# First normalisation stage: ScalarE start-up and the order of its squares over the token tiles

A Trainium2 kernel in raw Bass, reviewed for correctness before it was run.

## The reference

~~~python
import math
import jax, jax.numpy as jnp
from jax import lax
import numpy as np
D_MODEL = 1024
BATCH = 1
SEQ = 1024
DEPTH = 1
DEC_BATCH = 8
DEC_SEQ = 4
PAST_LEN = 8192
PAGE_SIZE = 128
GLA_WIDTH = D_MODEL // 2
S5_WIDTH = D_MODEL - GLA_WIDTH
GLA_HEADS = 4
GLA_DV = GLA_WIDTH // GLA_HEADS
GLA_DK = GLA_DV // 2
GLA_RANK = 16
GLA_TAU = 16.0
GLA_CHUNK = 64
S5_GROUP_CH = 16
S5_GROUPS = S5_WIDTH // S5_GROUP_CH
S5_STATE = 64
PEER_KEYS = 128
PEER_EXPERTS = PEER_KEYS * PEER_KEYS
PEER_HEADS = 8
PEER_DQ = 256
PEER_TOPK = 16
PEER_BLOCK = 128
EPS = 1e-6
SPLIT_SIZES = (GLA_HEADS * GLA_DK, GLA_HEADS * GLA_DK, GLA_WIDTH, GLA_WIDTH, GLA_RANK, S5_WIDTH)
IN_COLS = sum(SPLIT_SIZES)
SPLIT_POINTS = tuple(int(v) for v in np.cumsum(SPLIT_SIZES)[:-1])
kernel_name = 'hymba_gla_s5_peer_step'
def rmsnorm(x, gain):
    xf = x.astype(jnp.float32)
    y = xf * lax.rsqrt(jnp.mean(xf * xf, axis=-1, keepdims=True) + EPS)
    return (y * gain.astype(jnp.float32)).astype(x.dtype)
def gla_mixer(q, k, v, log_a, s0):
    f32 = jnp.float32
    B, L, H, _ = q.shape
    C = math.gcd(L, GLA_CHUNK)
    n = L // C
    def to_chunks(t):
        return t.astype(f32).reshape(B, n, C, H, t.shape[-1]).transpose(1, 0, 3, 2, 4)
    qc, kc, vc, ac = map(to_chunks, (q * (GLA_DK ** -0.5), k, v, log_a))
    causal = jnp.tril(jnp.ones((C, C), dtype=bool))[:, :, None]
    def step(S, inp):
        qb, kb, vb, ab = inp
        b = jnp.cumsum(ab, axis=2)
        o_inter = jnp.einsum('bhcd,bhde->bhce', qb * jnp.exp(b), S)
        diff = b[:, :, :, None, :] - b[:, :, None, :, :]
        decay = jnp.exp(jnp.where(causal, diff, -jnp.inf))
        scores = jnp.einsum('bhid,bhijd,bhjd->bhij', qb, decay, kb)
        o = o_inter + jnp.einsum('bhij,bhje->bhie', scores, vb)
        b_last = b[:, :, -1:, :]
        S_new = jnp.exp(b_last[:, :, 0, :])[..., None] * S + jnp.einsum(
            'bhcd,bhce->bhde', kb * jnp.exp(b_last - b), vb)
        return S_new, o
    S_fin, o = lax.scan(step, s0.astype(f32), (qc, kc, vc, ac))
    o = o.transpose(1, 0, 3, 2, 4).reshape(B, L, H, vc.shape[-1])
    return o, S_fin
def s5_mixer(u, s_re, s_im, lam_re, lam_im, log_dt, b_re, b_im, c_re, c_im, d_skip):
    f32 = jnp.float32
    Bsz, L, _ = u.shape
    ug = u.astype(f32).reshape(Bsz, L, S5_GROUPS, S5_GROUP_CH)
    dt = jnp.exp(log_dt.astype(f32))[:, None]
    lr, li = lam_re.astype(f32), lam_im.astype(f32)
    mag = jnp.exp(lr * dt)
    ab_re, ab_im = mag * jnp.cos(li * dt), mag * jnp.sin(li * dt)
    den = lr * lr + li * li
    nr, ni = ab_re - 1.0, ab_im
    f_re = (nr * lr + ni * li) / den
    f_im = (ni * lr - nr * li) / den
    br, bi = b_re.astype(f32), b_im.astype(f32)
    bb_re = f_re[..., None] * br - f_im[..., None] * bi
    bb_im = f_re[..., None] * bi + f_im[..., None] * br
    bu_re = jnp.einsum('blgc,gpc->blgp', ug, bb_re)
    bu_im = jnp.einsum('blgc,gpc->blgp', ug, bb_im)
    sr, si = s_re.astype(f32), s_im.astype(f32)
    bu_re = bu_re.at[:, 0].add(ab_re * sr - ab_im * si)
    bu_im = bu_im.at[:, 0].add(ab_re * si + ab_im * sr)
    a_re = jnp.broadcast_to(ab_re, bu_re.shape)
    a_im = jnp.broadcast_to(ab_im, bu_im.shape)
    def combine(e1, e2):
        a1r, a1i, b1r, b1i = e1
        a2r, a2i, b2r, b2i = e2
        return (a1r * a2r - a1i * a2i,
                a1r * a2i + a1i * a2r,
                a2r * b1r - a2i * b1i + b2r,
                a2r * b1i + a2i * b1r + b2i)
    _, _, h_re, h_im = lax.associative_scan(combine, (a_re, a_im, bu_re, bu_im), axis=1)
    y = (jnp.einsum('blgp,gcp->blgc', h_re, c_re.astype(f32))
         - jnp.einsum('blgp,gcp->blgc', h_im, c_im.astype(f32)))
    y = y + d_skip.astype(f32).reshape(S5_GROUPS, S5_GROUP_CH) * ug
    return y.reshape(Bsz, L, S5_WIDTH), h_re[:, -1], h_im[:, -1]
def peer_ffn(h, w_query, sub_keys, expert_u, expert_v):
    f32 = jnp.float32
    Bsz, L, D = h.shape
    T = Bsz * L
    ht = h.reshape(T, D)
    q = (ht @ w_query).reshape(T, PEER_HEADS, 2, PEER_DQ // 2)
    s = jnp.einsum('thpd,hpnd->thpn', q, sub_keys).astype(f32)
    top_s, top_i = lax.top_k(s, PEER_TOPK)
    cand_s = top_s[:, :, 0, :, None] + top_s[:, :, 1, None, :]
    cand_i = top_i[:, :, 0, :, None] * PEER_KEYS + top_i[:, :, 1, None, :]
    cand_s = cand_s.reshape(T, PEER_HEADS, PEER_TOPK * PEER_TOPK)
    cand_i = cand_i.reshape(T, PEER_HEADS, PEER_TOPK * PEER_TOPK)
    fin_s, pos = lax.top_k(cand_s, PEER_TOPK)
    fin_i = jnp.take_along_axis(cand_i, pos, axis=-1)
    gate = jax.nn.softmax(fin_s, axis=-1)
    idx = fin_i.reshape(T, PEER_HEADS * PEER_TOPK)
    gate = gate.reshape(T, PEER_HEADS * PEER_TOPK).astype(h.dtype)
    pad = (-T) % PEER_BLOCK
    nb = (T + pad) // PEER_BLOCK
    xb = jnp.pad(ht, ((0, pad), (0, 0))).reshape(nb, PEER_BLOCK, D)
    ib = jnp.pad(idx, ((0, pad), (0, 0))).reshape(nb, PEER_BLOCK, -1)
    gb = jnp.pad(gate, ((0, pad), (0, 0))).reshape(nb, PEER_BLOCK, -1)
    def block(args):
        xk, ik, gk = args
        act = jax.nn.gelu(jnp.einsum('tkd,td->tk', expert_u[ik], xk))
        return jnp.einsum('tk,tkd->td', gk * act, expert_v[ik])
    out = lax.map(block, (xb, ib, gb))
    return out.reshape(nb * PEER_BLOCK, D)[:T].reshape(Bsz, L, D)
def decoder_layer(x, s_gla, s_re, s_im, norm1, w_in, w_a2, b_a2, gla_norm,
                  lam_re, lam_im, log_dt, b_re, b_im, c_re, c_im, d_skip,
                  w_glu, b_glu, w_out, norm2, peer_wq, peer_keys, peer_u, peer_v):
    Bsz, L, _ = x.shape
    h = rmsnorm(x, norm1)
    proj = h @ w_in
    q, k, v, g, a_lr, u = jnp.split(proj, SPLIT_POINTS, axis=-1)
    log_a = jax.nn.log_sigmoid((a_lr @ w_a2 + b_a2).astype(jnp.float32)) / GLA_TAU
    q = q.reshape(Bsz, L, GLA_HEADS, GLA_DK)
    k = k.reshape(Bsz, L, GLA_HEADS, GLA_DK)
    v = v.reshape(Bsz, L, GLA_HEADS, GLA_DV)
    log_a = log_a.reshape(Bsz, L, GLA_HEADS, GLA_DK)
    o_gla, s_gla_new = gla_mixer(q, k, v, log_a, s_gla)
    o_gla = rmsnorm(o_gla.astype(x.dtype), gla_norm).reshape(Bsz, L, GLA_WIDTH) * jax.nn.silu(g)
    y_s5, sre_new, sim_new = s5_mixer(u, s_re, s_im, lam_re, lam_im, log_dt,
                                      b_re, b_im, c_re, c_im, d_skip)
    z = jax.nn.gelu(y_s5.astype(x.dtype))
    o_s5 = z * jax.nn.sigmoid(z @ w_glu + b_glu)
    x = x + jnp.concatenate([o_gla, o_s5], axis=-1) @ w_out
    x = x + peer_ffn(rmsnorm(x, norm2), peer_wq, peer_keys, peer_u, peer_v)
    return (x, s_gla_new.astype(s_gla.dtype), sre_new.astype(s_re.dtype), sim_new.astype(s_im.dtype))
def setup_inputs(seed: int = 0) -> dict:
    key = jax.random.key(seed)
    ks = iter(jax.random.split(key, 40))
    f32 = jnp.float32
    def nrm(shape, scale):
        return scale * jax.random.normal(next(ks), shape, f32)
    Ld = DEPTH
    n_idx = jnp.arange(S5_STATE, dtype=f32)
    return {
        'x_prompt': nrm((BATCH, SEQ, D_MODEL), 1.0),
        'x_sample': nrm((DEC_BATCH, DEC_SEQ, D_MODEL), 1.0),
        'state_gla': nrm((Ld, DEC_BATCH, GLA_HEADS, GLA_DK, GLA_DV), 4.0),
        'state_s5_re': nrm((Ld, DEC_BATCH, S5_GROUPS, S5_STATE), 1.0),
        'state_s5_im': nrm((Ld, DEC_BATCH, S5_GROUPS, S5_STATE), 1.0),
        'norm1': 1.0 + nrm((Ld, D_MODEL), 0.02),
        'w_in': nrm((Ld, D_MODEL, IN_COLS), D_MODEL ** -0.5),
        'w_a2': nrm((Ld, GLA_RANK, GLA_HEADS * GLA_DK), GLA_RANK ** -0.5),
        'b_a2': 2.0 + nrm((Ld, GLA_HEADS * GLA_DK), 0.1),
        'gla_norm': 1.0 + nrm((Ld, GLA_HEADS, GLA_DV), 0.02),
        's5_lam_re': -0.5 + nrm((Ld, S5_GROUPS, S5_STATE), 0.01),
        's5_lam_im': math.pi * n_idx + nrm((Ld, S5_GROUPS, S5_STATE), 0.01),
        's5_log_dt': jax.random.uniform(next(ks), (Ld, S5_GROUPS), f32, math.log(1e-3), math.log(1e-1)),
        's5_b_re': nrm((Ld, S5_GROUPS, S5_STATE, S5_GROUP_CH), (2 * S5_GROUP_CH) ** -0.5),
        's5_b_im': nrm((Ld, S5_GROUPS, S5_STATE, S5_GROUP_CH), (2 * S5_GROUP_CH) ** -0.5),
        's5_c_re': nrm((Ld, S5_GROUPS, S5_GROUP_CH, S5_STATE), (2 * S5_STATE) ** -0.5),
        's5_c_im': nrm((Ld, S5_GROUPS, S5_GROUP_CH, S5_STATE), (2 * S5_STATE) ** -0.5),
        's5_d': nrm((Ld, S5_WIDTH), 1.0),
        'w_glu': nrm((Ld, S5_WIDTH, S5_WIDTH), S5_WIDTH ** -0.5),
        'b_glu': nrm((Ld, S5_WIDTH), 0.02),
        'w_out': nrm((Ld, D_MODEL, D_MODEL), D_MODEL ** -0.5),
        'norm2': 1.0 + nrm((Ld, D_MODEL), 0.02),
        'peer_wq': nrm((Ld, D_MODEL, PEER_HEADS * PEER_DQ), D_MODEL ** -0.5),
        'peer_keys': nrm((Ld, PEER_HEADS, 2, PEER_KEYS, PEER_DQ // 2), (PEER_DQ // 2) ** -0.5),
        'peer_u': nrm((Ld, PEER_EXPERTS, D_MODEL), D_MODEL ** -0.5),
        'peer_v': nrm((Ld, PEER_EXPERTS, D_MODEL), PEER_HEADS ** -0.5),
        'final_norm': 1.0 + nrm((D_MODEL,), 0.02),
    }
def reference(x_prompt, x_sample, state_gla, state_s5_re, state_s5_im, norm1, w_in, w_a2, b_a2,
              gla_norm, s5_lam_re, s5_lam_im, s5_log_dt, s5_b_re, s5_b_im, s5_c_re, s5_c_im, s5_d,
              w_glu, b_glu, w_out, norm2, peer_wq, peer_keys, peer_u, peer_v, final_norm):
    xp, xs = x_prompt, x_sample
    gp, rp, ip, gs, rs, is_ = [], [], [], [], [], []
    for l in range(DEPTH):
        params = (norm1[l], w_in[l], w_a2[l], b_a2[l], gla_norm[l], s5_lam_re[l], s5_lam_im[l],
                  s5_log_dt[l], s5_b_re[l], s5_b_im[l], s5_c_re[l], s5_c_im[l], s5_d[l],
                  w_glu[l], b_glu[l], w_out[l], norm2[l], peer_wq[l], peer_keys[l], peer_u[l], peer_v[l])
        zg = jnp.zeros((xp.shape[0], GLA_HEADS, GLA_DK, GLA_DV), xp.dtype)
        zs = jnp.zeros((xp.shape[0], S5_GROUPS, S5_STATE), xp.dtype)
        xp, g_new, r_new, i_new = decoder_layer(xp, zg, zs, zs, *params)
        gp.append(g_new); rp.append(r_new); ip.append(i_new)
        xs, g_new, r_new, i_new = decoder_layer(xs, state_gla[l], state_s5_re[l], state_s5_im[l], *params)
        gs.append(g_new); rs.append(r_new); is_.append(i_new)
    y_prompt = rmsnorm(xp, final_norm)
    y_sample = rmsnorm(xs, final_norm)
    return (y_prompt, y_sample, jnp.stack(gp), jnp.stack(rp), jnp.stack(ip),
            jnp.stack(gs), jnp.stack(rs), jnp.stack(is_))
_drawn_inputs = setup_inputs
def setup_inputs(seed=0):
    import zlib
    import numpy as np
    out = dict(_drawn_inputs(seed))
    spreads = {}
    factors = {'gla_norm': 9.349,
     's5_lam_re': 47.456,
     'b_glu': 73.714,
     'final_norm': 21.918,
     'norm2': 11.021}
    for name, (base, spread) in spreads.items():
        noise = np.random.default_rng([zlib.crc32(name.encode()), seed]).standard_normal(out[name].shape)
        drawn = base * np.exp(spread * noise) if base else spread * noise
        out[name] = __import__('jax').numpy.asarray(drawn.astype(out[name].dtype))
    for name, factor in factors.items():
        out[name] = (out[name] * factor).astype(out[name].dtype)
    return out
~~~

## The kernel before

This version passed the check below.

Parts that the change does not touch are left out, as marked.

~~~python
import math
from contextlib import ExitStack
import concourse.bass as bass
from concourse import mybir
ALU = mybir.AluOpType
ACT = mybir.ActivationFunctionType
AX = mybir.AxisListType
F32 = mybir.dt.float32
F32R = mybir.dt.float32r
I32 = mybir.dt.int32
U32 = mybir.dt.uint32
P = 128
D = 1024
KD = D // P
SEQ = 1024
NSEQ, SLEN = 8, 4
TS = NSEQ * SLEN
T = SEQ + TS
NTP = SEQ // P
NT = NTP + 1
NW = T // 3
H, DK, DV = 4, 64, 128
GC = 64
RANK = 16
TAU = 16.0
G, GCH, ST = 32, 16, 64
GP = G // 2
SC = 8
NM = SEQ // SC
NMS = NM + NSEQ
W4 = 512
EPS = 1e-6
NK = 128
PH = 8
TOPK = 16
NE = NK * NK
NSEL = PH * TOPK
QC, KC, VC, GTC, AC, UC = 0, 256, 512, 1024, 1536, 1552
def rows(t):
    return P if t < NTP else TS
LIVE_SEMS = []
def new_sem(nc, name):
    LIVE_SEMS.append(nc.alloc_semaphore(name))
    return LIVE_SEMS[-1]
def clear_sems(nc):
    nc.clear_and_free_semaphores(LIVE_SEMS)
    LIVE_SEMS.clear()
    nc.all_engine_barrier()
class Count:
    def __init__(self, sem):
        self.sem, self.n = sem, 0
    def up(self, k=1):
        self.n += k
        return self.n
TWO_PI = (6.28125, 0.0019350051879882812, 3.0199159819567e-07)
ROUND = 1.5 * 2 ** 23
class Zones:
    def __init__(self, ctx, nc, sizes):
        self.room = {}
        for name, n in sizes:
            self.room[name] = ctx.enter_context(nc.sbuf_tensor("zone_" + name, [P, n], F32))
    def view(self, name, pattern, start=0, parts=P, **dims):
        n = math.prod(dims.values())
        return self.room[name][0:parts, start:start + n].rearrange(f"p ({pattern}) -> p {pattern}", **dims)
OUTER = (("o_b", 4 * T),)
KEPT = (("qk", 4 * T), ("v", NT * W4), ("g", GP * 2 * (SC + 1) * GCH), ("s_all", 4 * T))
INNER = (("la", G * P), ("u", 2 * GP * NMS), ("z_t", 4 * T))
NPAR, NPAR_C = 2, 2
CA = G * GCH // P
class Shapes:
    def __init__(self, ctx, nc):
        def sb(name, shape):
            return ctx.enter_context(nc.sbuf_tensor("sh_" + name, shape, F32))
        self.ident = sb("ident", [P, P])
        self.mask = sb("mask", [P, P])
        self.mask_s = sb("mask_s", [TS, TS])
        self.seq_col = sb("seq_col", [P, NSEQ, TS])
        self.seq_row = sb("seq_row", [TS, NSEQ])
        self.keep = sb("keep", [P, T])
        self.ident_ready, self.keep_ready = new_sem(nc, "sh_ident_ready"), new_sem(nc, "sh_keep_ready")
        self.zeroed, self.shaped, self.filled = new_sem(nc, "sh_zeroed"), new_sem(nc, "sh_shaped"), new_sem(nc, "sh_filled")
    def identity(self, nc, pool):
        nc.gpsimd.memset(self.ident[:], 0.0).then_inc(self.zeroed, 1)
        pool.wait_ge(self.zeroed, 1)
        nc.gpsimd.affine_select(out=self.ident[:], in_=self.ident[:], compare_op=ALU.not_equal, fill=1.0, base=0,
                                pattern=[[-1, P]], channel_multiplier=1).then_inc(self.ident_ready, 1)
    def build(self, nc, pool):
        def select(ap, op, fill, base, pattern, mul):
            return nc.gpsimd.affine_select(out=ap, in_=ap, compare_op=op, fill=fill, base=base,
                                           pattern=pattern, channel_multiplier=mul)
        sc = self.seq_col[:]
        for x in (self.mask, self.mask_s, self.seq_col, self.seq_row, self.keep):
            nc.gpsimd.memset(x[:], 1.0).then_inc(self.filled, 1)
        pool.wait_ge(self.filled, 5)
        nc.gpsimd.memset(self.keep[:, 0:SEQ:GC], 0.0).then_inc(self.keep_ready, 1)
        nc.gpsimd.memset(self.keep[:, SEQ:T:SLEN], 0.0).then_inc(self.keep_ready, 1)
        select(self.mask[:], ALU.is_ge, 0.0, 0, [[1, P]], -1).then_inc(self.shaped, 1)
        select(self.mask_s[:], ALU.is_ge, 0.0, 0, [[1, TS]], -1).then_inc(self.shaped, 1)
        select(sc, ALU.is_ge, 0.0, 0, [[-SLEN, NSEQ], [1, TS]], 0).then_inc(self.shaped, 1)
        select(self.seq_row[:], ALU.is_ge, 0.0, 0, [[-SLEN, NSEQ]], 1).then_inc(self.shaped, 1)
        pool.wait_ge(self.shaped, 4)
        select(self.mask[:, GC:P], ALU.is_ge, 0.0, -GC, [[0, GC]], 1).then_inc(self.shaped, 1)
        select(self.mask_s[:].rearrange("p (s j) -> p s j", j=SLEN), ALU.is_ge, 0.0, 0,
               [[-SLEN, NSEQ], [0, SLEN]], 1).then_inc(self.shaped, 1)
        select(sc, ALU.is_ge, 0.0, SLEN - 1, [[SLEN, NSEQ], [-1, TS]], 0).then_inc(self.shaped, 1)
        select(self.seq_row[:], ALU.is_ge, 0.0, SLEN - 1, [[SLEN, NSEQ]], -1).then_inc(self.shaped, 1)
class Params:
    def __init__(self, ctx, nc):
        def sb(name, shape):
            return ctx.enter_context(nc.sbuf_tensor("s5_" + name, shape, F32))
        self.lam = sb("lam", [P, 2, GP])
        self.ldt = sb("ldt", [P, GP])
        self.bin = sb("bin", [P, 2, GP, GCH])
        self.cin = sb("cin", [P, 2, CA, ST])
        self.dd = sb("dd", [GCH, G])
        self.loaded, self.c_loaded = new_sem(nc, "s5_params_loaded"), new_sem(nc, "s5_c_loaded")
    def load_rows(self, queue, A, rows, loaded):
        lam, ldt, dd = rows
        for i, n in enumerate(("s5_lam_re", "s5_lam_im")):
            queue.dma_start(lam[:, i], A[n][0].rearrange("(q h) p -> q (h p)", h=2)).then_inc(loaded, 16)
        queue.dma_start(ldt[:], A["s5_log_dt"][0].rearrange("(q h) -> q h", h=2)).then_inc(loaded, 16)
        queue.dma_start(dd[:], A["s5_d"][0].rearrange("(g c) -> g c", c=GCH)).then_inc(loaded, 16)
    def load(self, queue, A):
        for i, n in enumerate(("s5_b_re", "s5_b_im")):
            queue.dma_start(self.bin[:, i], A[n][0].rearrange("(q h) p c -> (h p) q c", h=2)).then_inc(self.loaded, 16)
        for i, n in enumerate(("s5_c_re", "s5_c_im")):
            queue.dma_start(self.cin[:, i], A[n][0].rearrange("(a g) c p -> (g c) a p", a=CA)).then_inc(self.c_loaded, 16)
def norm1(nc, A, tiles, gain, h_t, params, weights):
    with ExitStack() as ctx:
        def sb(name, shape, dt=F32):
            return ctx.enter_context(nc.sbuf_tensor("n1_" + name, shape, dt))
        def sem(name):
            return new_sem(nc, "n1_" + name)
        x_sb = [sb(f"x{t}", [P, D]) for t in range(NT)]
        hn_sb = [sb(f"hn{b}", [P, D]) for b in range(2)]
        sq = sb("sq", [P, D])
        ss = sb("ss", [P, NT])
        rinv = sb("rinv", [P, NT])
        rstd = sb("rstd", [P, NT])
        gain_sb = sb("gain", [P, KD])
        grow = sb("grow", [KD, P])
        lam_r, ldt_r, dd_r = sb("lam_r", [GP, 2, P]), sb("ldt_r", [GP, 2]), sb("dd_r", [G, GCH])
        ldt_w = sb("ldt_w", [GP, 2, ST])
        ident = sb("ident", [P, P])
        tp = [ctx.enter_context(nc.psum_tensor(f"n1_tp{b}", [P, KD // 2, P], F32)) for b in range(4)]
        tg = ctx.enter_context(nc.psum_tensor("n1_tg", [P, KD], F32))
        tq = ctx.enter_context(nc.psum_tensor("n1_tq", [P, 3 * GP + G], F32))
        x_loaded = [sem(f"x_loaded{t}") for t in range(NT)]
        gain_loaded = sem("gain_loaded")
        ident_zero, ident_ready = sem("ident_zero"), sem("ident_ready")
        gain_turned, gain_ready = sem("gain_turned"), sem("gain_ready")
        sums, means, stds, normed = sem("sums"), sem("means"), sem("stds"), sem("normed")
        minv = sem("minv")
        turned, stored = sem("turned"), sem("stored")
        rows_loaded, widened, rows_turned = sem("rows_loaded"), sem("widened"), sem("rows_turned")
        block = ctx.enter_context(nc.Block())
        @block.sync
        def _(sp):
            for t in range(NT):
                sp.dma_start(x_sb[t][0:rows(t), :], tiles[t]).then_inc(x_loaded[t], 16)
                if t == 0:
                    sp.dma_start(grow[:], gain.rearrange("(k p) -> k p", p=P)).then_inc(gain_loaded, 16)
            params.load_rows(sp, A, (lam_r, ldt_r, dd_r), rows_loaded)
            for buf, src, loaded in weights:
                sp.dma_start(buf, src).then_inc(loaded, 16)
            params.load(sp, A)
        @block.gpsimd
        def _(pool):
            nc.gpsimd.memset(ident[:], 0.0).then_inc(ident_zero, 1)
            pool.wait_ge(ident_zero, 1)
            nc.gpsimd.affine_select(out=ident[:], in_=ident[:], compare_op=ALU.not_equal, fill=1.0, base=0,
                                    pattern=[[-1, P]], channel_multiplier=1).then_inc(ident_ready, 1)
        @block.scalar
        def _(act):
            def square(t):
                r = rows(t)
                act.wait_ge(x_loaded[t], 16)
                if t >= 1:
                    act.wait_ge(sums, t)
                nc.scalar.activation(sq[0:r], x_sb[t][0:r], ACT.Square,
                                     accum_out=ss[0:r, t:t + 1]).then_inc(sums, 1)
            square(0)
            for t in range(NT):
                r = rows(t)
                if t + 1 < NT:
                    square(t + 1)
                act.wait_ge(means, t + 1)
                nc.scalar.activation(rstd[0:r, t:t + 1], rinv[0:r, t:t + 1], ACT.Sqrt).then_inc(stds, 1)
                act.wait_ge(stds, t + 1)
                if t >= 2:
                    act.wait_ge(turned, 2 * (t - 1))
                nc.scalar.activation(hn_sb[t % 2][0:r], x_sb[t][0:r], ACT.Copy,
                                     scale=rstd[0:r, t:t + 1]).then_inc(normed, 1)
        @block.tensor
        def _(pe):
            pe.wait_ge(ident_ready, 1)
            pe.wait_ge(gain_loaded, 16)
            nc.tensor.transpose(tg[:], grow[:], ident[0:KD, 0:KD]).then_inc(gain_turned, 1)
            for t in range(NT):
                r = rows(t)
                pe.wait_ge(normed, t + 1)
                for half in range(2):
                    if t >= 2:
                        pe.wait_ge(stored, 2 * (t - 2) + half + 1)
                    for k in range(KD // 2):
                        c = (half * (KD // 2) + k) * P
                        mm = nc.tensor.transpose(tp[2 * (t % 2) + half][:, k, 0:r],
                                                 hn_sb[t % 2][0:r, c:c + P], ident[0:r, 0:r])
                    mm.then_inc(turned, 1)
                if t == NTP - 1:
                    pe.wait_ge(rows_loaded, 16 * 4)
                    pe.wait_ge(widened, 1)
                    for i in range(2):
                        nc.tensor.transpose(tq[:, i * GP:(i + 1) * GP], lam_r[:, i], ident[0:GP, 0:GP])
                    nc.tensor.transpose(tq[:, 2 * GP:3 * GP], ldt_w[:].rearrange("q h p -> q (h p)"), ident[0:GP, 0:GP])
                    nc.tensor.transpose(tq[0:GCH, 3 * GP:], dd_r[:], ident[0:G, 0:G]).then_inc(rows_turned, 1)
        @block.vector
        def _(dve):
            dve.wait_ge(gain_turned, 1)
            nc.vector.tensor_copy(gain_sb[:], tg[:]).then_inc(gain_ready, 1)
            def mean(t):
                r = rows(t)
                dve.wait_ge(sums, t + 1)
                nc.vector.tensor_scalar(ss[0:r, t:t + 1], ss[0:r, t:t + 1], 1.0 / D, EPS,
                                        ALU.mult, ALU.add).then_inc(minv, 1)
                dve.wait_ge(minv, t + 1)
                nc.vector.reciprocal(rinv[0:r, t:t + 1], ss[0:r, t:t + 1]).then_inc(means, 1)
            mean(0)
            dve.wait_ge(gain_ready, 1)
            for t in range(NT):
                r = rows(t)
                if t + 1 < NT:
                    mean(t + 1)
                if t == NTP - 1:
                    dve.wait_ge(rows_loaded, 16 * 4)
                    nc.vector.tensor_copy(ldt_w[:], ldt_r[:].unsqueeze(2).broadcast_to([GP, 2, ST])).then_inc(widened, 1)
                for half in range(2):
                    dve.wait_ge(turned, 2 * t + half + 1)
                    k0 = half * (KD // 2)
                    nc.vector.tensor_tensor(
                        h_t[:, k0:k0 + KD // 2, t * P:t * P + r], tp[2 * (t % 2) + half][:, :, 0:r],
                        gain_sb[:, k0:k0 + KD // 2].unsqueeze(2).broadcast_to([P, KD // 2, r]),
                        ALU.mult).then_inc(stored, 1)
            dve.wait_ge(rows_turned, 1)
            nc.vector.tensor_copy(params.lam[:], tq[:, 0:2 * GP].rearrange("p (i q) -> p i q", i=2))
            nc.vector.tensor_copy(params.ldt[:], tq[:, 2 * GP:3 * GP])
            nc.vector.tensor_copy(params.dd[:], tq[0:GCH, 3 * GP:])
WP = 256
PIECES_IN = (UC, UC + WP, QC, QC + WP, VC, VC + WP, GTC, GTC + WP)
NPAIR = NT // 2 + 1
A_USES = (("u", 2 * NPAIR, "act"), ("qk", 12, "act"), ("alr", 3, "act"), ("la", 6, "dve"), ("v", 2 * NPAIR, "act"),
          ("g", 2 * NPAIR, "act"))
B_USES = (("c", 1, "dve"), ("b", 8, "act"), ("k", 8, "act"), ("ut", 8, "dve"), ("us", 1, "dve"), ("s0", 1, "dve"),
          ("v", 16, "act"), ("y", 8, "act"), ("ys", 8, "act"), ("fin", 1, "dve"), ("z", SC, "dve"), ("zs", 1, "dve"),
          ("glu", 12, "act"))
class Banks:
    def __init__(self, ctx, nc, tag, uses):
        self.bank = [ctx.enter_context(nc.psum_tensor(f"{tag}{b}", [P, W4], F32)) for b in range(4)]
        self.done = new_sem(nc, tag + "_done")
        self.taken = {e: new_sem(nc, f"{tag}_taken_{e}") for e in ("act", "dve")}
        self.first, self.reader = {}, []
        for what, count, engine in uses:
            self.first[what] = len(self.reader)
            self.reader += [engine] * count
    def number(self, what, i):
        return self.first[what] + i
    def taken_by(self, n):
        return self.reader[n], self.reader[0:n + 1].count(self.reader[n])
    def of(self, what, i):
        return self.bank[self.number(what, i) % 4]
def front(nc, A, O, h_t, params, w, w_loaded, zones, us_nat, shapes, fac, fac_s):
    with ExitStack() as ctx:
        def sb(name, shape, dt=F32):
            return ctx.enter_context(nc.sbuf_tensor("fr_" + name, shape, dt))
        def sem(name):
            return new_sem(nc, "fr_" + name)
        NA = 8
        w_in, w_glu = A["w_in"][0], A["w_glu"][0]
        w_dram = w_in.rearrange("(k p) c -> p k c", p=P)
        u_sb = zones.view("u", "g r c", g=G, r=SC, c=GCH)
        qk_t = zones.view("qk", "c t", c=4, t=T)
        la_t = zones.view("la", "c t", c=2, t=T)
        v_sb = zones.view("v", "s c", s=NT, c=W4)
        g_sb = zones.view("g", "s c", s=NT, c=W4)
        alr_t = sb("alr", [RANK, T])
        wa = sb("wa", [P, KD, RANK])
        wa2 = sb("wa2", [RANK, H * DK])
        ba2 = sb("ba2", [P, 2])
        small = zones.view("qk", "n k q", n=5, k=NA, q=GP)
        ang, nrot, aab, sn, cs = (small[:, i] for i in range(5))
        few = zones.view("qk", "n q", start=5 * NA * GP, n=14, q=GP)
        dt, lrdt, mag = few[:, 0], few[:, 1], few[:, 2]
        a1, a2, f = few[:, 3:5], few[:, 5:7], few[:, 7:9]
        q = few[:, 9:14]
        q0 = sb("q0", [P, GP])
        halfpi = sb("halfpi", [P, 1])
        ba = zones.view("z_t", "i q k c", i=2, q=GP, k=SC, c=GCH)
        kk = zones.view("z_t", "g k c", parts=GCH, g=G, k=SC, c=GCH)
        ca = zones.view("g", "i q k c", i=2, q=GP, k=SC + 1, c=GCH)
        bbz = zones.view("v", "i g c", i=2, g=G, c=GCH)
        dg = zones.view("v", "g c", start=2 * G * GCH, parts=GCH, g=G, c=GCH)
        tmp = zones.view("la", "i q s", i=2, q=GP, s=P)
        tw = zones.view("o_b", "i q m", i=2, q=GP, m=NM + 1)
        bm = zones.view("s_all", "q i s", q=GP, i=2, s=P)
        toe = zones.view("la", "g s", g=G, s=P)
        r8 = sb("r8", [P, GP])
        a4 = sb("a4", [P, 2, GP])
        us8 = zones.view("qk", "g r c", parts=NSEQ, g=G, r=SC, c=GCH)
        x_g = zones.view("v", "g m", g=G, m=NMS)
        s_all = zones.view("s_all", "i q m", i=2, q=GP, m=NM + 1)
        v = zones.view("u", "i q m", i=2, q=GP, m=NMS)
        s0_in = sb("s0_in", [P, 2, P])
        s0 = sb("s0", [P, 2, NSEQ, GP])
        fin = sb("fin", [P, 2, NSEQ + 1, GP])
        fin_o = sb("fin_o", [P, 2, P])
        finp_o = us_nat[0:GP, 0:2 * P].rearrange("q (i s) -> q i s", i=2)
        z = zones.view("u", "r c", r=SC, c=W4)
        zs = zones.view("o_b", "j c", parts=NSEQ, j=SLEN, c=W4)
        z_t = zones.view("z_t", "c t", c=4, t=T)
        wg = zones.view("s_all", "k c", k=4, c=W4)
        sg = [zones.view("s_all", "o n", start=4 * W4 + b * NW, o=1, n=NW)[:, 0] for b in range(2)]
        o_b = zones.view("o_b", "c t", c=4, t=T)
        bg = sb("bg", [P, 4])
        ident = shapes.ident
        t1, t2 = (zones.view("u", "c t", start=i * 2 * T, c=2, t=T) for i in range(2))
        eq, ek = (zones.view("z_t", "c t", start=i * 2 * T, c=2, t=T) for i in range(2))
        qz = zones.view("s_all", "h t", h=H, t=T)
        df = sb("df", [P, 2, 2, NTP * 2])
        pa = Banks(ctx, nc, "fr_a", A_USES)
        pb = Banks(ctx, nc, "fr_b", B_USES)
        small_loaded, state_loaded, glu_loaded = sem("small_loaded"), sem("state_loaded"), sem("glu_loaded")
        shaped, bbz_zero, us_zero, us_loaded = shapes.ident_ready, sem("bbz_zero"), sem("us_zero"), sem("us_loaded")
        step, dted, angled, absd, trig = sem("step"), sem("dted"), sem("angled"), sem("absd"), sem("trig")
        b_ready, k_ready, tabled, negated, kk_ready = sem("b_ready"), sem("k_ready"), sem("tabled"), sem("negated"), sem("kk_ready")
        toe_zero, toe_loaded, swept, fin_ready, fin_stored, written = (
            sem("toe_zero"), sem("toe_loaded"), sem("swept"), sem("fin_ready"), sem("fin_stored"), sem("written"))
        o_ready = sem("o_ready")
        la_absd, la_exped, la_logged, diffed, factored, qz_zero = (
            sem("la_absd"), sem("la_exped"), sem("la_logged"), sem("diffed"), sem("factored"), sem("qz_zero"))
        block = ctx.enter_context(nc.Block())
        NY = GP // 2
        def last_use(piece):
            if piece in (0, 1):
                return pa.number("u", NPAIR * (piece + 1) - 1)
            if piece in (2, 3):
                return pa.number("qk", 6 * (piece - 1) - 1)
            what = "v" if piece < 6 else "g"
            return pa.number(what, NPAIR * (piece % 2 + 1) - 1)
        @block.sync
        def _(sp):
            sp.dma_start(wa[:], w_dram[:, :, AC:AC + RANK]).then_inc(small_loaded, 16)
            sp.dma_start(wa2[:], A["w_a2"][0]).then_inc(small_loaded, 16)
            sp.dma_start(ba2[:], A["b_a2"][0].rearrange("(c p) -> p c", p=P)).then_inc(small_loaded, 16)
            sp.dma_start(bg[:], A["b_glu"][0].rearrange("(k p) -> p k", p=P)).then_inc(small_loaded, 16)
            for i, n in enumerate(("state_s5_re", "state_s5_im")):
                sp.dma_start(s0_in[:, i, :], A[n][0].rearrange("s (q h) p -> (s q) (h p)", h=2)).then_inc(state_loaded, 16)
            def weights(piece):
                sp.wait_ge(pa.done, last_use(piece - 2) + 1)
                c = PIECES_IN[piece]
                sp.dma_start(w[piece % 2][:], w_dram[:, :, c:c + WP]).then_inc(w_loaded[piece % 2], 16)
            weights(2)
            sp.wait_ge(us_zero, 1)
            sp.wait_ge(pa.taken["act"], NPAIR + 1)
            for j in range(SLEN):
                sp.dma_start(us8[:, :, SC - SLEN + j, :], us_nat[j:TS:SLEN, :].rearrange("s (g c) -> s g c", g=G)
                             ).then_inc(us_loaded, 16)
            weights(3)
            sp.wait_ge(toe_zero, 1)
            for r in range(SC):
                sp.dma_start(toe[r * GCH:(r + 1) * GCH, :, r * GCH:],
                             kk[:, :, 0:SC - r, :].rearrange("c g k d -> c g (k d)")).then_inc(toe_loaded, 16)
            weights(4)
            weights(5)
            sp.wait_ge(fin_stored, 2)
            for i, (ds, dp) in enumerate(((O[6][0], O[3][0, 0]), (O[7][0], O[4][0, 0]))):
                sp.dma_start(ds.rearrange("s (q h) p -> (s q) (h p)", h=2), fin_o[:, i, :]).then_inc(written, 16)
                sp.dma_start(dp.rearrange("(q h) p -> q (h p)", h=2), finp_o[:, i, :]).then_inc(written, 16)
            sp.wait_ge(pb.done, pb.number("ys", NY))
            sp.dma_start(wg[:], w_glu.rearrange("(k p) c -> p k c", p=P)).then_inc(glu_loaded, 16)
            weights(6)
            weights(7)
            sp.wait_ge(written, 64)
        @block.gpsimd
        def _(pool):
            shapes.identity(nc, pool)
            nc.gpsimd.memset(bbz, 0.0).then_inc(bbz_zero, 1)
            shapes.build(nc, pool)
            pool.wait_ge(tabled, 1)
            nc.gpsimd.memset(us8[:, :, 0:SC - SLEN, :], 0.0).then_inc(us_zero, 1)
# ... lines 390 to 638 left out
        def _(dve):
# ... lines 640 to 645 left out
            def cmul(out, x, a, shape):
# ... lines 647 to 655 left out
                settle()
            def square(out, x):
                cmul([out[:, i, :].unsqueeze(2) for i in range(2)], [x[:, i, :].unsqueeze(2) for i in range(2)],
                     [x[:, i, :].unsqueeze(2) for i in range(2)], [P, GP, 1])
# ... lines 660 to 707 left out
            tt(f[:, 1, :], f[:, 1, :], q[:, 1, :], ALU.mult)
            square(a2, a1)
            square(a4[:], a2)
            def over(x, n, i):
                return x[:, i, :].unsqueeze(2).broadcast_to([P, GP, n])
# ... lines 713 to 844 left out
            NCH = SEQ // GC
# ... lines 846 to 873 left out
def gla_out(nc, qk_t, qz, v_sb, g_sb, fac, fac_s, shapes, gla_norm, state_in, state_prompt, state_sample,
            o_b, w_out, x_tiles, x2_tiles, ss2, lead):
    with ExitStack() as ctx:
        def sb(name, shape, dt=F32):
            return ctx.enter_context(nc.sbuf_tensor("gl_" + name, shape, dt))
        def ps(name, shape):
            return ctx.enter_context(nc.psum_tensor("gl_" + name, shape, F32))
# ... lines 881 to 887 left out
        S = sb("S", [P, 2, DV])
# ... lines 889 to 925 left out
        LAG = 2
# ... lines 927 to 1060 left out
        def _(act):
# ... lines 1062 to 1071 left out
            for t in range(NT):
# ... lines 1073 to 1077 left out
                act.wait_ge(step, 2 * (t + 1))
                nc.scalar.activation(rstd[0:r], rinv[0:r], ACT.Sqrt).then_inc(stded, 1)
                sum_squares(t - LAG - 1)
            for t in range(NT - LAG - 1, NT):
# ... lines 1082 to 1197 left out
PARTS = ((0, 0), (0, 1), (1, 0))
NU = 2 * PH
NEG = -3.0e38
ORDER = (2, 3, 4, 5, 6, 7, 0, 1, 8)
ND = 6
TD = ND * P
NSP = 2
TSP = NSP * P + TS
WB = TD // 2
NB3 = (WB, WB, TSP)
COLS = NSP * NSEL + NSEL // 4
PACK = P // TS
# ... lines 1210 to 1218 left out
class Lead:
    def __init__(self, ctx, nc, gain, wq):
        self.ctx, self.gain, self.wq = ctx, gain, wq
        self.x_in, self.wide_in, self.w_in = (nc.alloc_semaphore("lead_" + n) for n in ("x_in", "wide_in", "w_in"))
        self.stored = [nc.alloc_semaphore(f"lead_stored{b}") for b in range(3)]
    def sems(self):
        return [self.x_in, self.wide_in, self.w_in] + self.stored
    def place(self, nc):
        self.room = self.ctx.enter_context(nc.sbuf_tensor("lead", [P, 3, D], F32, side="right"))
# ... lines 1228 to 1236 left out
def peer_scores(nc, lead, up, tiles, ss2, wq, keys, h_d, h_s, xs, s_sb, keys_room):
    with ExitStack() as ctx:
        def sb(name, shape, dt=F32):
            return ctx.enter_context(nc.sbuf_tensor("pq_" + name, shape, dt))
        def sem(name):
            return new_sem(nc, "pq_" + name)
        HALF = KD // 2
        NX, NHN = 4, 3
# ... lines 1245 to 1255 left out
        turn = [ctx.enter_context(nc.psum_tensor(f"pq_tp{b}", [P, W4], F32)) for b in range(4)]
        psc = turn[0:3]
        pq = [ctx.enter_context(nc.psum_tensor(f"pq_pq{b}", [P, W4], F32)) for b in range(3)]
        pk = ctx.enter_context(nc.psum_tensor("pq_pk", [P, 4, P], F32))
# ... lines 1260 to 1282 left out
        BESIDE = {3: ((0, 0),), 4: ((1, 0),), 6: ((0, 1),), 7: ((1, 1),), 8: ((0, 2), (1, 2))}
        KEYS_AT = {3: 0, 4: 1, 6: 2, 7: 3}
# ... lines 1285 to 1372 left out
        def _(act):
# ... lines 1374 to 1392 left out
            act.wait_ge(inverted, 1)
            nc.scalar.activation(rstd[:], rinv[:], ACT.Sqrt).then_inc(rooted, 1)
            high_w(0)
            high_w(1)
# ... lines 1397 to 1467 left out
class Up:
    NB = 3
    def __init__(self, ctx, nc, lead, u_d, act_d):
        def sem(name):
            return nc.alloc_semaphore("up_" + name)
        self.nc, self.u_d, self.act_d = nc, u_d, act_d
        self.u_sb = [lead.room[:, b] for b in range(2)]
        self.ident = ctx.enter_context(nc.sbuf_tensor("up_ident", [P, P], F32))
# ... lines 1476 to 1480 left out
    def place(self, ctx, nc, h):
        def sb(name, shape, dt=F32):
            return ctx.enter_context(nc.sbuf_tensor("up_" + name, shape, dt, side="right"))
# ... lines 1484 to 1486 left out
        self.pa = [ctx.enter_context(nc.psum_tensor(f"up_pa{b}", [P, W4], F32)) for b in range(2)]
    def place_turns(self, ctx, nc):
        self.pt = [ctx.enter_context(nc.psum_tensor(f"up_pt{b}", [P, W4], F32)) for b in range(2)]
# ... lines 1490 to 1537 left out
class Rows:
    def __init__(self, ctx, nc, tag, table, idx, first, count, given, more):
        self.nc, self.table, self.idx, self.first, self.count = nc, table, idx, first, count
        self.buf = given + [ctx.enter_context(nc.sbuf_tensor(f"{tag}_row{b}", [P, D], F32))[:] for b in range(more)]
# ... lines 1542 to 1565 left out
UP_TOPK = 7 * NT + 1
UP_GATES = NK - UP_TOPK
ROWS_A_TILE = 6
ROWS_TOPK = ROWS_A_TILE * (NT - 1)
POINTS = 28
EX_POINT = 20
CHOICE = (6, 7, 8, 0, 1, 2, 3, 4, 5)
def lows_by(q, point):
    return 14 * q + 14 * (point + 1) // POINTS
def peer_topk(nc, s_sb, sel_t, u_d, up, lead, xs, idx, gate, raw):
    with ExitStack() as ctx:
        def sb(name, shape, dt=F32):
            return ctx.enter_context(nc.sbuf_tensor("tk_" + name, shape, dt))
# ... lines 1579 to 1596 left out
        pt = ctx.enter_context(nc.psum_tensor("tk_pt", [P, 4, P], F32))
# ... lines 1598 to 1792 left out
GE = 4
WCH = 64
NCH = TD // WCH
BT = 4
NHB = 3
BANKS = TD // BT
PIECES = 4
STEPS = 3 * UP_GATES
EARLY = 18
LAST_WRITES = tuple(STEPS - EARLY + 2 + 3 * piece for piece in range(PIECES))
class Lower:
    def __init__(self, ctx, nc, up, v_d, w_d, act_d):
        self.ctx, self.nc, self.v_d, self.w_d, self.act_d = ctx, nc, v_d, w_d, act_d
        self.room = ctx.enter_context(nc.sbuf_tensor("room", [P, NK * WCH], F32, side="right"))
# ... lines 1807 to 1816 left out
    def place_first(self, nc):
        self.wx = [[[self.ctx.enter_context(nc.sbuf_tensor(f"lo_wx0{x}", [P, TD], F32R, side="right"))[:] for x in "hl"]]]
    def place(self, ctx, nc):
        def sb(name, shape):
            return ctx.enter_context(nc.sbuf_tensor("lo_" + name, shape, F32R))[:]
# ... lines 1822 to 1855 left out
def peer_gates(nc, sel_t, w_d, u_d, up, lead, xs, idx, raw, lower):
    with ExitStack() as ctx:
        def sb(name, shape, dt=F32):
            return ctx.enter_context(nc.sbuf_tensor("pg_" + name, shape, dt))
        def sem(name):
            return new_sem(nc, "pg_" + name)
        BC = WCH // BT
        NR = COLS - ROWS_TOPK
        iota = sb("iota", [P, P])
        with ExitStack() as hots:
            hot_i, hot_j = (hots.enter_context(nc.sbuf_tensor("pg_hot_" + x, [P, NHB, BT, P], F32, side="right")) for x in "ij")
# ... lines 1867 to 1869 left out
        pw = [ctx.enter_context(nc.psum_tensor(f"pg_pw{b}", [P, BT, P], F32)) for b in range(2)]
# ... lines 1871 to 1988 left out
NG = NK // GE
OUTS = 2 * ND
FIRST_ROW = 12
ROWS_EARLY = 18
FINAL = tuple(range(ND, NT)) + tuple(range(ND))
INVERSE_AFTER = {0: (0,), 1: (1,), 2: (2,), 3: (3,), 5: (4,), 7: (5,), 9: (6,), 11: (7,)}
def rows_by(at):
    return max(0, min(COLS, COLS * at // (OUTS * NG - ROWS_EARLY - FIRST_ROW)))
def peer_down(nc, v_d, up, lead, lower, x2_tiles, acc, acc_s, idx, gate, raw, final_norm, y_tiles):
    with ExitStack() as ctx:
        def sb(name, shape, dt=F32):
            return ctx.enter_context(nc.sbuf_tensor("pd_" + name, shape, dt))
# ... lines 2001 to 2005 left out
        NPO = 6
        po = [ctx.enter_context(nc.psum_tensor(f"pd_po{b}", [P, W4], F32)) for b in range(NPO)]
# ... lines 2008 to 2073 left out
        def _(act):
            nc.scalar.activation(raw[:], raw[:], ACT.Gelu_apprx_tanh).then_inc(active, 1)
            for m in range(1, NK):
# ... lines 2077 to 2081 left out
                if m == 1:
                    up.gelu(act, NK - 1, 1)
            def square(i):
                s = FINAL[i]
                if s < ND:
# ... lines 2087 to 2095 left out
            def root(i):
                r = height(FINAL[i])
                act.wait_ge(inverted, i + 1)
                nc.scalar.activation(rstd[0:r, i:i + 1], rinv[0:r, i:i + 1], ACT.Sqrt).then_inc(rooted, 1)
            for i in range(NT):
                square(i)
                root(i)
        @block.vector
# ... lines 2104 to 2193 left out
def mixers(nc, A, O, x_tiles, x2_tiles, ss2, lead):
    with ExitStack() as ctx:
        zones = Zones(ctx, nc, OUTER + KEPT)
        shapes = Shapes(ctx, nc)
        fac = ctx.enter_context(nc.sbuf_tensor("fac", [P, 3, 2, SEQ // GC], F32))
        fac_s = ctx.enter_context(nc.sbuf_tensor("fac_s", [P, 2, NSEQ], F32))
        with ExitStack() as c3:
            h_t = c3.enter_context(nc.sbuf_tensor("h_t", [P, KD, T], F32))
            w = [c3.enter_context(nc.sbuf_tensor(f"pj_w{b}", [P, KD, WP], F32)) for b in range(2)]
# ... lines 2203 to 2207 left out
            us_nat = c3.enter_context(nc.sbuf_tensor("us_nat", [TS, W4], F32))
# ... lines 2209 to 2215 left out
def build(nc, A, O):
# ... lines 2217 to 2219 left out
    x2_d = nc.dram_tensor("x2_d", [NT * P, D], F32).ap()
    w_d = nc.dram_tensor("w_d", [NK, NCH, NK, WCH], F32).ap()
    act_d = nc.dram_tensor("act_d", [NK, NK, TD], F32).ap()
# ... lines 2223 to 2225 left out
    with nc.allow_non_contiguous_dma(reason="biases and S5 parameters, a few kilobytes"):
        x2_order, y_order = [x2_tiles[t] for t in ORDER], [y_tiles[t] for t in ORDER]
        with ExitStack() as ctx:
            ss2 = ctx.enter_context(nc.sbuf_tensor("ss2", [P, NT], F32))
# ... lines 2230 to 2233 left out
            idx = ctx.enter_context(nc.sbuf_tensor("idx", [P, COLS], U32))
            gate = ctx.enter_context(nc.sbuf_tensor("gate", [P, COLS], F32))
            raw = ctx.enter_context(nc.sbuf_tensor("raw", [P, COLS], F32))
            up = Up(ctx, nc, lead, u_d, act_d)
            turns = ExitStack()
            with ExitStack() as c1:
                xs = c1.enter_context(nc.sbuf_tensor("xs", [P, NSP + 1, D], F32))
                h_d = [c1.enter_context(nc.sbuf_tensor(f"h_d{x}", [P, KD, TD], F32R)) for x in "hl"]
                sel_t = c1.enter_context(nc.sbuf_tensor("sel_t", [P, 3, TD], F32))
                with ExitStack() as c2:
                    s_sb = c2.enter_context(nc.sbuf_tensor("s_sb", [P, NT, NU, NK], F32))
                    with ExitStack() as c3:
                        h_s = [c3.enter_context(nc.sbuf_tensor(f"h_s{x}", [P, KD, TSP], F32R)) for x in "hl"]
# ... lines 2247 to 2255 left out
            acc = ctx.enter_context(nc.sbuf_tensor("acc", [P, ND, D], F32))
            acc_s = ctx.enter_context(nc.sbuf_tensor("acc_s", [P, NSP + 1, D], F32))
            peer_down(nc, v_d, up, lead, lower, x2_order, acc, acc_s, idx, gate, raw, A["final_norm"], y_order)
_INS = ['x_prompt', 'x_sample', 'state_gla', 'state_s5_re', 'state_s5_im', 'norm1', 'w_in', 'w_a2', 'b_a2', 'gla_norm',
        's5_lam_re', 's5_lam_im', 's5_log_dt', 's5_b_re', 's5_b_im', 's5_c_re', 's5_c_im', 's5_d', 'w_glu', 'b_glu',
        'w_out', 'norm2', 'peer_wq', 'peer_keys', 'peer_u', 'peer_v', 'final_norm']
_OUTS = [(1, SEQ, D), (NSEQ, SLEN, D), (1, 1, H, DK, DV), (1, 1, G, ST), (1, 1, G, ST),
         (1, NSEQ, H, DK, DV), (1, NSEQ, G, ST), (1, NSEQ, G, ST)]
def kernel(**inputs):
# ... lines 2265 to 2269 left out
    for name in _INS:
        a = _np.ascontiguousarray(inputs[name])
        arrays[f"in_{name}_dram"] = a
        args[name] = nc.dram_tensor(f"in_{name}_dram", a.shape, F32, kind="ExternalInput").ap()
    outs = [nc.dram_tensor(f"out_{i}_dram", shape, F32, kind="ExternalOutput").ap() for i, shape in enumerate(_OUTS)]
# ... lines 2275 to 2278 left out
~~~

## The change

The change shortens the start of `norm1` on ScalarE. A one-column `Sqrt` into a scratch tile `early` is issued while the first token tile is still loading, so the activation table that holds the square root is already active when the first real `Sqrt` comes. The square of tile 1 moves behind the normalisation of tile 0, so that normalisation no longer waits for tile 1's load; from tile 1 on, squares again run one tile ahead.

~~~diff
--- before.py
+++ after.py
@@ -133,8 +133,9 @@
             return new_sem(nc, "n1_" + name)
         x_sb = [sb(f"x{t}", [P, D]) for t in range(NT)]
         hn_sb = [sb(f"hn{b}", [P, D]) for b in range(2)]
         sq = sb("sq", [P, D])
+        early = sb("early", [P, 1])
         ss = sb("ss", [P, NT])
         rinv = sb("rinv", [P, NT])
         rstd = sb("rstd", [P, NT])
         gain_sb = sb("gain", [P, KD])
@@ -178,12 +179,16 @@
                 if t >= 1:
                     act.wait_ge(sums, t)
                 nc.scalar.activation(sq[0:r], x_sb[t][0:r], ACT.Square,
                                      accum_out=ss[0:r, t:t + 1]).then_inc(sums, 1)
+            act.wait_ge(ident_zero, 1)
+            nc.scalar.activation(early[:], ident[:, 0:1], ACT.Sqrt)
             square(0)
             for t in range(NT):
                 r = rows(t)
-                if t + 1 < NT:
+                if t == 1:
+                    square(1)
+                if 1 <= t < NT - 1:
                     square(t + 1)
                 act.wait_ge(means, t + 1)
                 nc.scalar.activation(rstd[0:r, t:t + 1], rinv[0:r, t:t + 1], ACT.Sqrt).then_inc(stds, 1)
                 act.wait_ge(stds, t + 1)
~~~

## The check

The check is the build for the chip, then a run in the instruction-level simulator with its race detector on. The run must end, and the outputs must be finite and agree with the reference within bounds. The ways it can end:

A. it passes
B. a data race: two accesses to the same memory (SBUF, PSUM or DRAM) that nothing orders, a PSUM bank conflict among them
C. a semaphore race: a wait that different increments can meet, or an increment or clear that is not ordered with a wait and can change what the wait sees
D. deadlock or hang: instructions wait on each other for ever, whether the build finds the cycle, the simulator stops, or the run times out
E. NaN or inf turns up in an output or on the way
F. wrong values: finite, but they differ from the reference by more than the check allows
G. a read of memory that was never written or still holds another tile's data, or an access out of bounds
H. the build refuses the kernel: no space, an operand or instruction that the hardware rules do not allow, or a check of the builder such as low-precision accumulation
I. the chip stops the program with an error

## The review, before the run

**The new square order.** With `NT = 9`, the old code ran `square(0)` and then `square(t + 1)` at trips 0 to 7. The new code runs `square(0)` before the loop and nothing at trip 0. Trip 1 runs `square(1)` and `square(2)`, and trips 2 to 7 run `square(3)` to `square(8)`. Each tile is squared once and in order, so `sums` still ends at 9. Each `act.wait_ge(sums, t)` is met by the previous square on the same engine, which also orders the reuse of `sq`.

**Deadlock.**
- At trip 0 ScalarE waits `means >= 1`. VectorE gives this from `mean(0)`, which waits for `sums >= 1` and needs no square of tile 1.
- VectorE then enters its own trip 0 and calls `mean(1)`, which waits `sums >= 2`. ScalarE reaches `square(1)` after issuing `hn_sb[0]`, with no wait on TensorE or on VectorE's tile 0 store.
- At trip 1 `means >= 2` needs only `sums >= 2`, which is already given.
- At trip t >= 2 the wait `turned >= 2 * (t - 1)` covers tiles 0 to t-2. For TensorE these need `stored` up to tile t-4. VectorE's store of tile j needs `mean(j + 1)`, so `sums >= j + 2`, which is long past. There is no cycle.
- `act.wait_ge(ident_zero, 1)` depends only on GpSimd's first memset.

**Buffers around the reordering.**
- `hn_sb[t % 2]` is still guarded by `turned`, and the `tp` banks by `stored`.
- The columns of `ss`, `rinv` and `rstd` are separate per tile, with `sums`, `means` and `stds` between writer and reader.
- `early` has one writer and no reader, and four bytes per partition do not threaten space.

**Semaphores.** `ident_zero` is raised once and now has two waiters, both for 1. Nothing clears it inside the block. No other increment can meet either wait.

**Numerics.** `Sqrt` of 0 or 1 is finite and the result is unused. The Trainium skill's page "ScalarE: Activation LUTs" says cheap functions sit in every table set, so warming the table this way is a sensible aim.

**The early read of `ident`: least trust.** ScalarE now does:

`act.wait_ge(ident_zero, 1)`
`nc.scalar.activation(early[:], ident[:, 0:1], ACT.Sqrt)`

`ident_zero` marks only the end of the memset. GpSimd waits on the same value and then rewrites the whole tile in place:

`pool.wait_ge(ident_zero, 1)`
`nc.gpsimd.affine_select(out=ident[:], in_=ident[:], ...).then_inc(ident_ready, 1)`

The memset is ordered before the ScalarE read, so the read is of written memory. The select is not ordered with it in either direction. ScalarE does not wait for `ident_ready`. The new activation increments nothing and GpSimd waits only for `ident_zero`, so GpSimd cannot be waiting for it.

Both engines are released by the same increment. They then touch the same bytes, column 0 of all 128 partitions: ScalarE reads while GpSimd writes, and the select sets element (0, 0) to 1.0. The Trainium skill's architecture page says engines run in parallel and are ordered only by semaphores, so no engine order closes this.

That the value does not matter does not order the accesses. A race detector sees a read and a write of `ident[:, 0:1]` with no path between them. TensorE, the other reader of `ident`, waits `ident_ready` and is safe. Waiting `ident_ready` on ScalarE, or reading a column nobody rewrites, would close the hole.

The only escape is a detector that misses this pair because the small read finishes quickly, and nothing in the code supports relying on that.

Chances: A 6%, B 89%, C 1%, D 1%, E 0.5%, F 0.5%, G 1%, H 0.5%, I 0.5%.

Forecast: B.

## The result

The version failed with a data race.

~~~text
RaceCondition: Single-core race (core 0)
WRITE(n1_ident) without proper synchronization with prior op READ(n1_ident) which is Activation instruction #1, but this WRITE is only synchronized with Activation instructions through #0.
Prior Instruction I-82 : ACT Activation wait:S[n1_ident_zero]>=1 out=[dt.float32@n1_early_set:[[1, 128], [1, 1]]] in=[dt.float32@n1_ident_set:[[128, 128], [1, 1]], 0, 1, 0] func=ActivationFunctionType.Sqrt 
Current Instruction I-76 :  PL TensorScalarAffineSelect out=[dt.float32@n1_ident_set:[[128, 128], [1, 128]]] in=[R[Pool_val_1065353216_77], dt.float32@n1_ident_set:[[128, 128], [1, 128]]] base=0 pattern=[[-1, 128]] channel_multiplier=1 compare_op=AluOpType.not_equal fill_value=nan  update:S[n1_ident_ready]++1
~~~

## The repair

A later version passed the same check. Against the failing version:

~~~diff
--- before.py
+++ after.py
@@ -174,19 +174,19 @@
         @block.scalar
         def _(act):
             def square(t):
                 r = rows(t)
                 act.wait_ge(x_loaded[t], 16)
                 if t >= 1:
                     act.wait_ge(sums, t)
                 nc.scalar.activation(sq[0:r], x_sb[t][0:r], ACT.Square,
                                      accum_out=ss[0:r, t:t + 1]).then_inc(sums, 1)
-            act.wait_ge(ident_zero, 1)
+            act.wait_ge(ident_ready, 1)
             nc.scalar.activation(early[:], ident[:, 0:1], ACT.Sqrt)
             square(0)
             for t in range(NT):
                 r = rows(t)
                 if t == 1:
                     square(1)
                 if 1 <= t < NT - 1:
                     square(t + 1)
                 act.wait_ge(means, t + 1)
~~~

## Why

**The fault.** The change adds a read of `ident` on ScalarE:

`act.wait_ge(ident_zero, 1)`
`nc.scalar.activation(early[:], ident[:, 0:1], ACT.Sqrt)`

GpSimd makes `ident` in two steps. A memset fills it with zeros and raises `ident_zero` to 1. GpSimd then waits for that same value and runs `affine_select` with `out=ident[:]` and `in_=ident[:]`, which raises `ident_ready`. So `ident_zero` marks the end of the first write, not of the last.

**How the message comes about.**
1. The memset completes and `ident_zero` becomes 1.
2. This single increment releases two waiters: `act.wait_ge(ident_zero, 1)` on ScalarE and `pool.wait_ge(ident_zero, 1)` on GpSimd.
3. ScalarE reads column 0 on 128 partitions. The message prints this as `in=[dt.float32@n1_ident_set:[[128, 128], [1, 1]], 0, 1, 0]`, with the wait `S[n1_ident_zero]>=1`.
4. GpSimd writes the whole tile, printed as `out=[dt.float32@n1_ident_set:[[128, 128], [1, 128]]]`. Column 0 lies inside it.

The read follows the memset, so it is not a read of unwritten memory. Nothing orders the read with the second write. The new activation has no `then_inc`, and before the select GpSimd waits for nothing but `ident_zero`, so it does not know that the read is over. ScalarE does not wait for `ident_ready`, so it does not know that the write is over.

The tool reports the pair with the read as the prior operation. It says that the write "is only synchronized with Activation instructions through #0", while the read is "Activation instruction #1". ScalarE's new `Sqrt` is the first activation in its program in this block. GpSimd waits only for its own memset, so the write is ordered after no activation of this block.

**The repair.** One line changes: `act.wait_ge(ident_zero, 1)` becomes `act.wait_ge(ident_ready, 1)`. The order is now one chain: memset, `ident_zero`, `affine_select`, `ident_ready`, ScalarE's read. After `ident_ready` no instruction in the block writes `ident`. TensorE's reads wait for the same semaphore, and these reads of `ident` do not conflict with ScalarE's read of it. The last write now truly precedes the read, so the repair cures the race rather than hiding it.

The new wait brings no cycle. `ident_ready` is raised once by GpSimd, whose program in this block waits only for its own memset.

**What has nothing to do with it.** The repaired version keeps the tile `early` and the new order of the squares (`if t == 1:` and `if 1 <= t < NT - 1:`), and it passed. Neither of these needed a change. The extra `Sqrt` is the racing read itself; it stays too, with only the wait before it changed.

**What the evidence does not settle.** No run shows whether the early `Sqrt` or the later `square(1)` saves time, nor what the longer wait for `ident_ready` costs. Raising a semaphore from the activation and making GpSimd wait for it before the select would also order the pair, at the price of holding back the identity; not run.

## On a chip

Probably no wrong output: the read cannot change `ident`, and `early` is never read, so whichever bytes ScalarE sees are thrown away; this rests on the code. The skill's SBUF page gives ScalarE ports of its own and names no error for an unordered read beside a write there, but no chip run is shown.

## The review in hindsight

The forecast was right. The step that decided it was to ask what `ident_zero` stands for: it "marks only the end of the memset", while GpSimd waits on the same value and rewrites the tile in place. The review then closed both directions, since ScalarE does not wait for `ident_ready`, the new activation increments nothing and GpSimd waits only for `ident_zero`. It also refused to let the unused result excuse the unordered pair, and the tool named exactly this read and this write.

One remark was loose. The review offered "reading a column nobody rewrites" as a remedy. No column of `ident` is of that kind: the select has `out=ident[:]`, and the message prints its output as 128 columns on 128 partitions. Only another tile could serve. The other remedy it named, waiting for `ident_ready`, is the repair that passed.

## What to carry to other kernels

When a new reader is attached to a tile built in several steps, find the semaphore raised by the last write, not the first one that makes the tile defined. If an engine waits on a semaphore and then rewrites the same tile, a second engine that waits on that same value and then reads the bytes being rewritten races with the rewrite, unless something else orders the two. A warm-up instruction whose result nobody uses still reads its operand, and the race detector holds it to the same ordering as any other read.
